# A change to a kernel

A Trainium2 kernel in raw Bass. Each change is traced through the code before it is run; then its result is given, and at the end why.

## The inputs

From the reference program:

~~~python
D_MODEL = 1024
BATCH = 1
SEQ = 512
DEPTH = 2
N_A = DEPTH // 2
N_B = DEPTH - N_A
DIFF_HEADS = 8
DIFF_HEAD_DIM = 64
DIFF_V_DIM = 2 * DIFF_HEAD_DIM
DIFF_QK_WIDTH = DIFF_HEADS * 2 * DIFF_HEAD_DIM
DIFF_V_WIDTH = DIFF_HEADS * DIFF_V_DIM
MLA_HEADS = 8
MLA_NOPE = 128
MLA_ROPE = 64
MLA_V = 128
Q_LORA = 384
KV_LORA = 256
D_FF = 4 * D_MODEL
ROPE_THETA = 10000.0
EPS = 1e-6
SUBLN_EPS = 1e-5
Q_BLOCK = 128
DEPTH_2 = 1
HEAD_DIM = 64
MIX_WIDTH = D_MODEL
GROUP_WIDTH = MIX_WIDTH // 4
CONV_WIDTH = 3
POOL_WINDOWS = (2, 4, 8, 16)
POOL_GROUP = GROUP_WIDTH // len(POOL_WINDOWS)
DSA_HEADS = GROUP_WIDTH // HEAD_DIM
IDX_HEADS = 8
IDX_DIM = 64
DSA_TOPK_MAX = 256
MOBA_HEADS = GROUP_WIDTH // HEAD_DIM
MOBA_BLOCK = 256
MOBA_TOPB_MAX = 3
REL_BUCKETS = 32
REL_MAX_DIST = 128
N_ATTN_HEADS = DSA_HEADS + MOBA_HEADS
D_FF_2 = -(-8 * D_MODEL // (3 * 256)) * 256
PLE_DIM = 256
MOBA_Q_BLOCK = 64
RMS_EPS = 1e-6
IN_COLS = sum(SPLIT_SIZES)
_drawn_inputs = setup_inputs
def setup_inputs(seed=0):
    out = dict(first_inputs(seed))
    for name, value in second_inputs(seed + 1).items():
        if name != "x":
            out[name + "_2"] = value
    return out
def setup_inputs(seed=0):
    import zlib
    import numpy as np
    out = dict(_drawn_inputs(seed))
    spreads = {}
    factors = {'lambda_q2': 8.0,
     'kv_in_norm_g': 7.063,
     'kv_norm_g': 7.062,
     'q_norm_g': 8.0,
     'pool_scale_2': 2.68,
     'g_ple_2': 23.573}
    for name, (base, spread) in spreads.items():
        noise = np.random.default_rng([zlib.crc32(name.encode()), seed]).standard_normal(out[name].shape)
        drawn = base * np.exp(spread * noise) if base else spread * noise
        out[name] = __import__('jax').numpy.asarray(drawn.astype(out[name].dtype))
    for name, factor in factors.items():
        out[name] = (out[name] * factor).astype(out[name].dtype)
    return out
~~~

## The kernel

This version passes the check below. Parts that the changes do not touch are left out, as marked.

~~~python
from contextlib import ExitStack
import numpy as np
import concourse.bass as bass
from concourse import mybir
F32 = mybir.dt.float32
F32R = mybir.dt.float32r
BF16 = mybir.dt.bfloat16
ALU = mybir.AluOpType
ACT = mybir.ActivationFunctionType
AX = mybir.AxisListType
P = 128
S = 512
QT = S // P
D = 1024
KD = D // P
CHUNK = 2048
HEADS = 8
# ... lines 18 to 41 left out
C, T = {}, {}
# ... lines 43 to 45 left out
        C[name], T[name] = c, t
# ... lines 47 to 65 left out
IDX_HEADS, TOPK = 8, 128
# ... lines 67 to 78 left out
FIRST, SECOND = slice(0, KD // 2 * 256), slice(KD // 2 * 256, KD * 256)
HALVES = (slice(0, S // 2), slice(S // 2, S))
RES_DVE, RES_POOL = (0, 3, 5, 7), (1, 2, 4, 6)
AHEAD = {1: (0, 1), 3: (2,), 4: (3,)}
POOL_GROUPS = ((0, slice(0, 64), 0, 2), (0, slice(64, 128), 1, 4), (1, slice(0, 64), 2, 8), (1, slice(64, 128), 3, 16))
# ... lines 84 to 87 left out
    pair, par = jb // 2, jb % 2
# ... lines 89 to 91 left out
T_JOB = [[_t_job(j, i) for i in range(QT)] for j in range(8)]
# ... lines 93 to 99 left out
POOL_LO = (C["w_in2"], C["att2"] + 2)
MIX_PAIR, MIX_POOL, MIX_CONV = (0, 1, 2, 6), (3, 4), (5, 7)
NB_HEAD = (4, 5, 6, 7, 0, 1, 2, 3)
OFF = [P * i * (i + 1) // 2 for i in range(QT)]
# ... lines 104 to 109 stand in the diff
        def sem(name):
            return ctx.enter_context(nc.semaphore(name))
        base = [(nc.sbuf_base + 31) // 32 * 32]
        top = nc.sbuf_usable_end
# ... lines 114 to 122 left out
        raw = [sb(f"raw{s}", [P, CHUNK]) for s in range(2)]
        whi = [sb(f"whi{s}", [P, CHUNK], F32R) for s in range(2)]
        wlo = [sb(f"wlo{s}", [P, CHUNK], F32R) for s in range(2)]
        xa_at = base[0]
        xa_hi, xa_lo = sb("xa_hi", [P, KD, S], F32R), sb("xa_lo", [P, KD, S], F32R)
        xb_at = base[0]
        xb = sb("xb", [P, KD, 2, S], F32R)
        xb_hi, xb_lo = xb[:, :, 0, :], xb[:, :, 1, :]
# ... lines 131 to 150 left out
        gsub = sb("gsub", [P, 1])
# ... lines 152 to 155 left out
        G = base[0]
        K = 1024
        qk_raw = [at(f"qk_raw{j}", [P, 2, 2, S], F32, xb_at + (16 + 8 * j) * K) for j in range(2)]
        v_tok = at("v_tok", [P, QT, D], F32, G)
        stage = [at(f"stage{s}", [P, 2, S], F32, G + (16 + 4 * s) * K) for s in range(2)]
        probs = [at(f"probs{s}", [P, 2, ROWLEN], F32, G + (24 + 10 * s) * K) for s in range(2)]
        pT = [at(f"pT{s}", [P, ROWLEN], F32, G + (44 + 5 * s) * K) for s in range(2)]
        o_raw = [at(f"o_raw{s}", [P, QT, P], F32, G + (54 + 2 * s) * K) for s in range(2)]
# ... lines 164 to 225 left out
        qr_hi = [at(f"qr_hi{j}", [P, S], F32R, xa_at + o * K) for j, o in enumerate((24, 26, 12, 28))]
        qr_lo = at("qr_lo", [P, 4, S], F32R, G + 16 * K)
        ckv = at("ckv", [P, 2, S], F32, G + 36 * K)
        ckv_hi, ckv_lo = (at(n, [P, 2, S], F32R, G + 40 * K + 4 * K * j) for j, n in enumerate(("ckv_hi", "ckv_lo")))
        cq_raw = at("cq_raw", [P, 3, S], F32, G + 48 * K)
        cq_hi, cq_lo = (at(n, [P, 3, S], F32R, G + 54 * K + 6 * K * j) for j, n in enumerate(("cq_hi", "cq_lo")))
        mla_probs = [at(f"mla_probs{s}", [P, ROWLEN], F32, G + 38 * K + 5 * K * s) for s in range(2)]
        mla_pT = [at(f"mla_pT{s}", [P, QT, S], F32, G + 48 * K + 8 * K * s) for s in range(2)]
        u_tmp = at("u_tmp", [P, 2, S], F32, G)
        u_sq = at("u_sq", [P, 2, S], F32, G + 4 * K)
        assert G + 66 * K <= top, (G, top)
# ... lines 237 to 243 stand in the diff
        tile_done = sem("tile_done")
        bank_free = [sem(f"bank_free{b}") for b in range(4)]
        first_full = sem("first_full")
        first_hi = sem("first_hi")
        first_lo = sem("first_lo")
# ... lines 249 to 254 stand in the diff
        gain_loaded = sem("gain_loaded")
        buckets_loaded = sem("buckets_loaded")
        dve_const = sem("dve_const")
# ... lines 258 to 275 left out
        score_free = [sem(f"score_free{c}") for c in range(2)]
# ... lines 277 to 287 left out
        a_done = sem("a_done")
        pn_done = sem("pn_done")
        tr_done = sem("tr_done")
        ptc_done = sem("ptc_done")
# ... lines 292 to 329 left out
        def gains_of(name):
            return lambda k: g(name, k)
# ... lines 332 to 337 left out
        X = dict(qkv=0, diff_o=8, mlp0=16, dkv=24, dq=32, ckv=40, cq=42, mla_o=45, mlp1=53, w_in=61, mix=69, p=77, ffn=79, ple=87)
# ... lines 339 to 347 left out
        def _(sp):
            def load(c, slot):
                if not isinstance(c, int) or c >= 2:
                    sp.wait_ge(wlo_done, c - 1)
                sp.dma_start(raw[slot][:, :], wst[c]).then_inc(raw_full[slot], 16)
# ... lines 353 to 370 left out
            sp.dma_start(raw[0][:, FIRST], wst[0][:, FIRST]).then_inc(first_full, 16)
            load_x(0)
            load_x(1)
            sp.dma_start(raw[0][:, SECOND], wst[0][:, SECOND]).then_inc(raw_full[0], 16)
# ... lines 375 to 378 left out
            for dst, src in consts:
                sp.dma_start(dst, src).then_inc(const_loaded, 16)
# ... lines 381 to 401 left out
            for n in range(HEADS):
# ... lines 403 to 405 left out
                if n >= 2:
                    sp.wait_ge(tile_done, T["mla"] + 4 * (n - 1))
# ... lines 408 to 417 left out
            sp.wait_ge(tile_done, T["wo_b"] + 1)
# ... lines 419 to 423 left out
            sp.wait_ge(tile_done, T["w_in"])
# ... lines 425 to 430 left out
            sp.wait_ge(tile_done, T["w_out"] + 1)
# ... lines 432 to 436 left out
            for j, half in enumerate(HALVES):
# ... lines 438 to 441 left out
        def _(pe):
            def products(out, lhs_hi, lhs_lo, rhs_hi, rhs_lo, first, last):
                pe.matmul(out, lhs_hi, rhs_hi, start=first, stop=False)
                pe.matmul(out, lhs_hi, rhs_lo, start=False, stop=False)
                return pe.matmul(out, lhs_lo, rhs_hi, start=False, stop=last)
            def bank_ready(t, per=0, i=0):
# ... lines 448 to 454 stand in the diff
                    pe.wait_ge(half_lo, half)
                else:
                    pe.wait_ge(wlo_done, c + 1)
                w_hi, w_lo = (w[slot][:, 0:kt * cols].rearrange("p (k m) -> p k m", k=kt) for w in (whi, wlo))
                for a0 in range(0, n, 2):
                    pair = range(a0, min(a0 + 2, n))
                    late = fresh is not None and a0 == 0
                    if pair_hook is not None:
                        pair_hook(a0)
                    for a in pair:
                        bank_ready(t0 + a, per, i)
                    for k in range(kt):
                        if isinstance(c, int) and c == 0 and k == KD // 2:
                            pe.wait_ge(wlo_done, 1)
                        if half is not None and k == KD // 2:
                            pe.wait_ge(wlo_done, c + 1)
                        if hook is not None:
                            hook(k)
# ... lines 473 to 479 stand in the diff
                                continue
                            mm = products(out, w_hi[:, k, m], w_lo[:, k, m], xhi[:, k, :], xlo[:, k, :],
                                          k == 0, k == kt - 1)
                            if k == kt - 1:
                                mm.then_inc(tile_done, 1)
                    for k in range(kt if late else 0):
# ... lines 486 to 492 stand in the diff
                parts = [[w[(c + j) % 2][:, :].rearrange("p (k m) -> p k m", k=KD) for w in (whi, wlo)] for j in range(2)]
                def by_high(j, k, part, start=False):
                    for a in range(2):
                        pe.matmul(ps[(t0 + 2 * j + a) % 4][:, :], parts[j][part][:, k, a * P:(a + 1) * P], xhi[:, k, :],
                                  start=start, stop=False)
                pe.wait_ge(half_lo, 3 * n0 + 1)
                for a in range(2):
                    bank_ready(t0 + a)
                for k in range(KD):
                    if k == KD // 2:
                        pe.wait_ge(wlo_done, c + 1)
# ... lines 504 to 512 left out
                pe.wait_ge(whi_done, c + 2)
# ... lines 514 to 516 left out
                for k in range(KD):
                    if k == KD // 2:
                        pe.wait_ge(wlo_done, c + 2)
                    by_high(1, k, 1)
                for j, (w_hi, _) in enumerate(parts):
                    for k in range(KD):
# ... lines 523 to 528 left out
                        for a in range(2):
                            out, m = ps[(t0 + 2 * j + a) % 4][:, :], slice(a * P, (a + 1) * P)
                            mm = pe.matmul(out, w_hi[:, k, m], xlo[:, k, :], start=False, stop=(k == KD - 1))
                            if k == KD - 1:
                                mm.then_inc(tile_done, 1)
            def tokens(slot, c, t0, xhi, xlo, per=0, i=0, parts=(0, 1)):
                pe.wait_ge(wlo_done, c + 1)
                w_hi = whi[slot][:, :].rearrange("p (k m) -> p k m", k=KD)
                w_lo = wlo[slot][:, :].rearrange("p (k m) -> p k m", k=KD)
                for u in parts:
                    bank_ready(t0 + u, per, i)
                    for half in range(2):
                        q = slice((2 * u + half) * P, (2 * u + half + 1) * P)
                        out = ps[(t0 + u) % 4][:, half * 256:half * 256 + 256]
                        for k in range(KD):
                            mm = products(out, xhi[:, k, q], xlo[:, k, q], w_hi[:, k, :], w_lo[:, k, :],
                                          k == 0, k == KD - 1)
                    mm.then_inc(tile_done, 1)
            def stat(n):
# ... lines 548 to 550 left out
                for q in range(QT):
                    mm = pe.matmul(STAT[:, q:q + 1], ssq[:, q * P:(q + 1) * P], ones[:, :], start=True, stop=True)
                mm.then_inc(stat_done, 1)
            def broadcast(n, src=None):
                if src is None:
                    pe.wait_ge(rstd_t_done, n + 1)
                    src = rstd_t[:, 4 * n:4 * n + 4]
                for q in range(QT):
                    mm = pe.matmul(BC[:, q * P:(q + 1) * P], src[:, q:q + 1].to_broadcast([P, P]), ident[:, :],
                                   start=True, stop=True)
                mm.then_inc(bc_done, 1)
# ... lines 562 to 568 left out
            def linear(stage, pairs, xhi, xlo, fresh, norm=None, hook=None):
                c, t = C[stage], T[stage]
                features(c % 2, c, t, xhi, xlo, fresh=fresh, hook=hook)
                features((c + 1) % 2, c + 1, t + 2, xhi, xlo,
                         hook=(lambda k: late_rstd(norm, k)) if norm is not None else None)
# ... lines 574 to 580 left out
            def mlp(stage, norm, xhi, xlo, hhi, hlo, x0, hid0, rows=False):
                c, t = C[stage], T[stage]
                def one_round(r, first):
                    for u in range(4):
                        hook = None
                        if first and u == 1:
                            hook = lambda k: broadcast(norm) if k == 4 else None
# ... lines 588 to 608 left out
            def diff_scores(n, i):
                banks = score_banks(n)
# ... lines 611 to 618 left out
                else:
                    for comp in range(2):
                        pe.wait_ge(score_free[comp], 4 * n + i)
                q = slice(P * i, P * i + P)
                for comp in range(2):
                    rows = slice(64 * comp, 64 * comp + 64)
                    pe.matmul(ps[banks + comp][:, 0:P * (i + 1)], stage[n % 2][rows, 0, q],
                              stage[n % 2][rows, 1, 0:P * (i + 1)], start=True, stop=True).then_inc(score_done, 1)
            def qkv_part(c, u, halves):
                if u == 0 and 0 in halves:
                    pe.wait_ge(wlo_done, c + 1)
                w_hi, w_lo = (w[c % 2][:, :].rearrange("p (k m) -> p k m", k=KD) for w in (whi, wlo))
                b = CHUNK_BANKS[c] + u
                if 0 in halves:
                    pe.wait_ge(bank_free[b], CHUNK_USE[c])
                    if c == SWAP + 6:
                        pe.wait_ge(score_free[u], 4 * (SWAP + 1))
                for half in halves:
                    if is_rope(c):
                        m = slice(u * P, u * P + P)
                        for k in range(4 * half, 4 * half + 4):
                            mm = products(ps[b][:, :], w_hi[:, k, m], w_lo[:, k, m], xa_hi[:, k, :], xa_lo[:, k, :],
                                          k == 0, k == KD - 1)
                    else:
                        q = slice((2 * u + half) * P, (2 * u + half + 1) * P)
                        for k in range(KD):
                            mm = products(ps[b][:, 256 * half:256 * half + 256], xa_hi[:, k, q], xa_lo[:, k, q],
# ... lines 646 to 652 stand in the diff
                    if j == 0 and not (isinstance(n, int) and n < 1):
                        pe.wait_ge(ptc_done, 4 * n)
# ... lines 655 to 661 stand in the diff
                if not (isinstance(n, int) and n < 1):
                    pe.wait_ge(taken, n)
                for j, i in enumerate(TR_ORDER):
                    pe.wait_ge(ptc_done, 4 * n + j + 1)
                    for kt in range(i + 1):
                        mm = pe.matmul(O_PS[:, i * P:(i + 1) * P], src[:, OFF[i] + kt * P:OFF[i] + (kt + 1) * P],
                                       vals[:, kt, bass.ts(head, P)], start=(kt == 0), stop=(kt == i))
                mm.then_inc(o_done, 1)
            def turn(src, n, x_before):
                pe.wait_ge(on_done, n + 1)
                if not (isinstance(n, int) and n < 1):
                    pe.wait_ge(xl_done, x_before)
                for i in range(QT):
# ... lines 675 to 681 stand in the diff
                    for u in range(2):
                        pe.wait_ge(bank_free[CHUNK_BANKS[c] + u], CHUNK_USE[c] + 1)
                weighted(pT[n % 2], v_tok, n, n, oc_done)
            def diff_step(n):
# ... lines 686 to 689 left out
                diff_transposes(n, (0, 1, 2))
                if n != SWAP:
                    diff_scores(n + 1, 0)
                diff_transposes(n, (3,))
                qkv_part(c, 1, (0,))
                diff_scores(n + 1, 1)
                qkv_part(c, 1, (1,))
                diff_scores(n + 1, 2)
                diff_weighted(n)
# ... lines 699 to 722 stand in the diff
                        pe.wait_ge(xl_done, X["diff_o"] + KD)
# ... lines 724 to 730 stand in the diff
                                pe.matmul(out, w_hi[:, m], xb_hi[:, k, :], start=False, stop=False)
                                pe.matmul(out, w_lo[:, m], xb_hi[:, k, :], start=False, stop=False)
            qkv_part(5, 0, (0,))
            diff_scores(0, 0)
# ... lines 735 to 738 left out
            qkv_part(5, 1, (1,))
            diff_scores(0, 3)
            for n in range(HEADS - 2):
                diff_step(n)
# ... lines 743 to 770 stand in the diff
            stat(2)
            features((c + 1) % 2, c + 1, t + 2, xa_hi, xa_lo, hook=lambda k: broadcast(2) if k == 4 else None)
            features(c % 2, c + 2, t + 4, xb_hi, xb_lo, fresh=(xh_done, xl_done, X["dq"]))
            features((c + 1) % 2, c + 3, t + 6, xb_hi, xb_lo, n=1)
            stat(3)
            c, t = C["ukv"], T["ukv"]
            features(c % 2, c, t, ckv_hi, ckv_lo, kt=2, cols=1024, n=8,
                     fresh=(xh_done, xl_done, X["ckv"]),
                     pair_hook=lambda a: broadcast(3) if a == 2 else None)
            pe.wait_ge(wlo_done, c + 2)
            stat(4)
            w_hi, w_lo = (w[(c + 1) % 2][:, :].rearrange("p (k m) -> p k m", k=2) for w in (whi, wlo))
            for q in range(QT):
                for half in range(2):
                    tt = t + 8 + 2 * q + half
                    bank_ready(tt)
                    for k in range(2):
                        rows, cols = slice(q * P, q * P + P), slice(512 * half, 512 * half + 512)
                        mm = products(ps[tt % 4][:, :], ckv_hi[:, k, rows], ckv_lo[:, k, rows],
                                      w_hi[:, k, cols], w_lo[:, k, cols], k == 0, k == 1)
                    mm.then_inc(tile_done, 1)
# ... lines 792 to 796 left out
            def mla_scores(par, n, tiles):
                if 0 in tiles:
                    pe.wait_ge(mla_full[par], 80 * (n // 2 + 1) if isinstance(n, int) else 80 + 40 * (n - par))
                for i in tiles:
# ... lines 801 to 805 left out
                    pe.matmul(b[:, 0:w], mla_qn[par][:, q], k_nope[:, n, 0:w], start=False, stop=True)\
                        .then_inc(tile_done, 1)
            def mla_weighted(par, n):
# ... lines 809 to 811 left out
                pe.wait_ge(ptc_done, 4 * (HEADS + n) + 4)
                for kt in range(QT):
                    mm = pe.matmul(MLA_O[par][:, P * kt:S], mla_v[par][:, kt, :], mla_pT[par][:, kt, P * kt:S],
                                   start=(kt == 0), stop=(kt == QT - 1))
                mm.then_inc(o_done, 1)
# ... lines 817 to 839 left out
            for q in range(QT):
                for j, sums in enumerate((ssq, sq_tmp)):
                    mm = pe.matmul(STAT[:, 2 * q + j:2 * q + j + 1], sums[:, q * P:(q + 1) * P], ones[:, :],
                                   start=True, stop=True)
            mm.then_inc(stat_done, 1)
# ... lines 845 to 856 left out
            for q in range(QT):
                mm = pe.transpose(STAT[:, IDX_HEADS * q:IDX_HEADS * (q + 1)], ik_iw[64:64 + IDX_HEADS, q * P:(q + 1) * P],
                                  ident[64:64 + IDX_HEADS, 64:64 + IDX_HEADS])
            mm.then_inc(iwt_done, 1)
            def index_scores(i):
                for hd in range(IDX_HEADS):
# ... lines 863 to 869 left out
                    pe.matmul(ps[tt % 4][:, 0:P * (i + 1)], iq[rows, hd // 2, P * i:P * i + P],
                              (ik_iw, ik_odd)[hd % 2][rows, 0:P * (i + 1)], start=True, stop=True).then_inc(tile_done, 1)
            def scores2(pair, tiles):
                jobs = (2 * pair, 2 * pair + 1)
                for i in tiles:
# ... lines 875 to 879 left out
                    for jb in jobs:
# ... lines 881 to 883 left out
                        mm = pe.matmul(ps[T_JOB[jb][i] % 4][:, 0:P * (i + 1)], q[rows, hd // 2, P * i:P * i + P],
# ... lines 885 to 894 left out
            def weighted2(jb):
# ... lines 896 to 901 left out
                for j, i in enumerate(TR_ORDER):
                    pe.wait_ge(ptc_done, 4 * n + j + 1)
                    for kt in range(i + 1):
                        mm = pe.matmul(O_PS[:, i * 64:(i + 1) * 64],
# ... lines 906 to 908 left out
            def turn2(pair):
# ... lines 910 to 912 left out
                for i in range(QT):
                    mm = pe.transpose(OT[:, i * P:(i + 1) * P], o2[pair % 2][:, i, :], ident[:, :])
# ... lines 915 to 928 left out
            for jb in range(8):
                ready = lambda j, i: (bank_free[T_JOB[jb][i] % 4], T_JOB[jb][i] // 4 + 1)
# ... lines 931 to 939 left out
                if jb == 7:
                    pe.wait_ge(pool_d_done, 4)
                    pe.wait_ge(poolw_full, 16)
                    for a in range(2):
                        bank_ready(T_POOL + a)
                        pe.matmul(ps[(T_POOL + a) % 4][:, :], pool_w[:, a, :], pool_d[:, a, :], start=True, stop=True)\
                            .then_inc(tile_done, 1)
# ... lines 947 to 957 left out
            def proj(u):
                c, t = C[f"proj{u}"], T[f"proj{u}"]
                features(c % 2, c, t, p_hi, p_lo, kt=2, cols=512, hook=lambda k: stat(8 + 2 * u) if k == 1 else None)
                features(c % 2, c, t + 2, p_hi, p_lo, kt=2, cols=512, a_from=2,
                         hook=lambda k: broadcast(8 + 2 * u) if k == 0 else None)
# ... lines 963 to 991 left out
            slot = (c + 3) % 2
            features(slot, c + 3, t + 6, xb_hi, xb_lo, n=1)
            w_hi, w_lo = (w[slot][:, :].rearrange("p (k m) -> p k m", k=KD)[:, :, P:2 * P] for w in (whi, wlo))
            for j, half in enumerate(HALVES):
                bank_ready(t + 7 + j)
                for k in range(KD):
                    mm = products(ps[(t + 7 + j) % 4][:, 0:S // 2], w_hi[:, k, :], w_lo[:, k, :],
                                  xb_hi[:, k, half], xb_lo[:, k, half], k == 0, k == KD - 1)
                mm.then_inc(tile_done, 1)
        @block.scalar
        def _(act):
            def hi(c0, j, t_before):
                slot = c0 % 2
                act.wait_ge(raw_full[slot], 16 * (c0 // 2 + 1) + 8 * j)
                if not isinstance(t_before, int) or t_before > 0:
                    act.wait_ge(tile_done, t_before)
                act.activation(whi[slot][:, :], raw[slot][:, :], ACT.Copy).then_inc(whi_done, 1)
            def bank_out(t, per=0, i=0):
                act.wait_ge(bank_free[t % 4], t // 4 + 1 + (per // 4) * i)
            def x_hi(dst, src, scale):
                act.activation(dst, src, ACT.Copy, scale=scale).then_inc(xh_done, 1)
# ... lines 1013 to 1016 left out
            act.activation(whi[0][:, FIRST], raw[0][:, FIRST], ACT.Copy).then_inc(first_hi, 1)
            act.wait_ge(gain_loaded, 16)
            for k in range(KD):
                if k == 4:
                    act.wait_ge(raw_full[0], 16)
                    act.activation(whi[0][:, SECOND], raw[0][:, SECOND], ACT.Copy).then_inc(whi_done, 1)
# ... lines 1023 to 1033 left out
            def take_v(c, u):
                b = CHUNK_BANKS[c] + u
                act.wait_ge(tile_done, 2 * c + u + 1)
# ... lines 1037 to 1048 left out
            def diff_exp(n, i):
                par, banks = n % 2, score_banks(n)
                for comp in range(2):
                    j = 4 * comp + i
                    act.wait_ge(nm_done, 8 * n + 2 * i + comp + 1)
                    if i == 0 and comp == 0 and n >= 2:
                        act.wait_ge(tr_done, 4 * (n - 1))
# ... lines 1056 to 1067 stand in the diff
                if not (isinstance(n, int) and n < 2):
                    act.wait_ge(ot_done, n - 1)
                act.activation(o_raw[par][:, :, :].rearrange("p a b -> p (a b)"), O_PS[:, :],
                               ACT.Copy).then_inc(oc_done, 1)
            def diff_square(par, n):
                act.wait_ge(orstd_done, n)
                act.wait_ge(oc_done, n + 1)
                act.activation(o_sq[:, :], o_raw[par][:, :, :].rearrange("p a b -> p (a b)"), ACT.Square).then_inc(sqo_done, 1)
            def head_hi(dst, n, n0, scale):
                act.wait_ge(ot_done, n0 + n + 1)
                act.activation(dst[:, n, :], OT[:, :], ACT.Copy, scale=scale).then_inc(xh_done, 1)
            def diff_step(n):
                c = head_chunk(n)
                if n >= 2:
                    head_hi(xb_hi, n - 2, 0, gsub[:, 0:1])
                if c is not None:
# ... lines 1084 to 1091 stand in the diff
                    take_v(c, 0)
# ... lines 1093 to 1098 stand in the diff
                    else:
                        take_v(c, 1)
                diff_exp(n + 1, 2)
                if n < 0:
                    take_v(c, 1)
                else:
                    diff_copy_o(n % 2, n)
                diff_exp(n + 1, 3)
# ... lines 1107 to 1122 stand in the diff
                    if u >= ahead:
                        hi(c + u + 1, 0, t + 2 * u)
                    for a in range(2):
                        bank_out(t + 2 * u + a)
                        x_hi(dst[:, 2 * u + a, :], h[:, 2 * u + a, :], gname(2 * u + a))
            def mlp(stage, hhi, dst, gname, rows=False):
                c, t = C[stage], T[stage]
                def one_round(r, first, last):
                    for u in range(4):
# ... lines 1132 to 1135 left out
                        if first and u == 2 and rows:
                            act.wait_ge(rows_mm, 1)
                            act.activation(bias_rows[0:HEADS, :], ps[PT0][0:HEADS, 0:ROWS], ACT.Copy).then_inc(rows_done, 1)
# ... lines 1139 to 1180 left out
            for q in range(QT):
                for half in range(2):
                    tt = t + 8 + 2 * q + half
                    act.wait_ge(tile_done, tt + 1)
# ... lines 1185 to 1202 left out
            def mla_copy_pT(par, n):
                for j, i in enumerate(TR_ORDER):
# ... lines 1205 to 1207 left out
                    act.activation(mla_pT[par][:, 0:i + 1, P * i:P * i + P],
                                   PT[i].rearrange("p (a b) -> p a b", a=i + 1),
                                   ACT.Copy).then_inc(ptc_done, 1)
# ... lines 1211 to 1231 left out
            def index_relu(i):
                for hd in range(IDX_HEADS):
                    j, tt = IDX_HEADS * (i - 1) + hd, T_IDX[i] + hd
                    act.wait_ge(tile_done, tt + 1)
# ... lines 1236 to 1320 left out
            def onto_residual(gname, n0, stage):
                def part(k):
                    done, order = (res_dve, RES_DVE) if k in RES_DVE else (res_pool, RES_POOL)
# ... lines 1324 to 1327 left out
                def second_hi(half):
# ... lines 1329 to 1331 left out
                    part, made = ((FIRST, half_hi), (SECOND, whi_done))[half]
# ... lines 1333 to 1399 left out
        def _(dve):
            def lo(c, slot):
                dve.wait_ge(whi_done, c + 1)
                dve.tensor_tensor(wlo[slot][:, :], raw[slot][:, :], whi[slot][:, :].bitcast(F32),
                                  ALU.subtract).then_inc(wlo_done, 1)
# ... lines 1405 to 1423 left out
            def lo_halves(c, halves=(0, 1)):
                dve.wait_ge(whi_done, c + 1)
                for half in halves:
                    part, made = ((FIRST, half_lo), (SECOND, wlo_done))[half]
# ... lines 1428 to 1450 left out
            for j in range(2):
                dve.tensor_tensor_reduce(out=lam_in[:, 2 * j, :], in0=lam_in[:, 2 * j, :],
                                         in1=lam_in[:, 2 * j + 1, :], scale=1.0, scalar=0.0, op0=ALU.mult,
                                         op1=ALU.add, accum_out=lam_ab[:, j:j + 1]).then_inc(lam_done, 1)
            dve.wait_ge(lam_exp, 1)
            dve.scalar_tensor_tensor(out=neg_lam[:, :], in0=lam_ab[:, 3:4], scalar=-LAMBDA_INIT, in1=lam_ab[:, 2:3],
                                     op0=ALU.add, op1=ALU.subtract).then_inc(dve_const, 1)
            dve.tensor_tensor(g_x2[:, :], gains_all("final"), gains_all("mix_pre"), ALU.mult).then_inc(dve_const, 1)
            dve.tensor_scalar(gsub[:, :], g("subln", 0), 1.0 - LAMBDA_INIT, None, ALU.mult).then_inc(dve_const, 1)
# ... lines 1460 to 1506 left out
            def diff_min(n, i):
                for comp in range(2):
                    j = 4 * comp + i
                    b, w = ps[score_banks(n) + comp], P * (i + 1)
                    dve.wait_ge(score_done, 8 * n + 2 * i + comp + 1)
                    dve.tensor_tensor_reduce(out=b[:, 0:w], in0=b[:, 0:w], in1=mask_row[:, S - w:S], scale=-DIFF_SCALE,
                                             scalar=3e38, op0=ALU.add, op1=ALU.min, accum_out=negmin[:, n % 2, j:j + 1])\
                       .then_inc(nm_done, 1)
            def diff_coefs(n):
                par = n % 2
                s1, s2 = rowsum[:, par, 0:QT], rowsum[:, par, QT:2 * QT]
                for comp in range(2):
                    dve.wait_ge(score_free[comp], 4 * n + 4)
# ... lines 1520 to 1526 left out
            def diff_combine(n):
                par = n % 2
                for i in TR_ORDER:
                    w = slice(OFF[i], OFF[i] + P * (i + 1))
                    dve.scalar_tensor_tensor(out=probs[par][:, 0, w], in0=probs[par][:, 1, w],
                                             scalar=coef2[:, par, i:i + 1], in1=probs[par][:, 0, w],
                                             op0=ALU.mult, op1=ALU.add).then_inc(a_done, 1)
            def diff_mean_square(n):
# ... lines 1535 to 1538 left out
                dve.scalar_tensor_tensor(out=o_ms[:, :], in0=o_ss[:, :], scalar=1.0 / P, in1=eps_o[:, n, :],
                                         op0=ALU.mult, op1=ALU.add).then_inc(oms_done, 1)
            def head_lo(dst, dst_hi, n, x0, scale):
                dve.wait_ge(xh_done, x0 + n + 1)
                dve.scalar_tensor_tensor(out=dst[:, n, :], in0=OT[:, :], scalar=scale,
                                         in1=dst_hi[:, n, :].bitcast(F32),
                                         op0=ALU.mult, op1=ALU.subtract).then_inc(xl_done, 1)
            def diff_step(n):
# ... lines 1547 to 1550 left out
                if c is not None:
                    lo(c + 1, (c + 1) % 2)
                if n >= 2:
                    head_lo(xb_lo, xb_hi, n - 2, X["diff_o"], gsub[:, 0:1])
# ... lines 1555 to 1558 left out
                if n < HEADS - 1:
                    for i in range(3):
                        diff_min(n + 1, i)
                if is_rope(c):
                    rope_part(c, 1)
                if n < HEADS - 1:
                    diff_min(n + 1, 3)
            dve.wait_ge(dve_const, 4)
# ... lines 1567 to 1606 stand in the diff
                    for u in range(4):
                        if not (first and u == 1):
                            lo(c + u + 1 + 8 * r, (c + u + 1) % 2)
                        if first and u == 0:
                            lo(c + 2, c % 2)
# ... lines 1612 to 1621 left out
                    for d in range(4):
                        lo(c + d + 5 + 8 * r, (c + d + 5) % 2)
                        for a in range(2):
                            add_residual(2 * d + a, t + 8 + 2 * d + a, 16, r)
                        if last:
                            for a in range(2):
                                k = 2 * d + a
                                x_lo(dst[:, k, :], h[:, k, :], gname(k), dst_hi[:, k, :], x0 + k)
                one_round(0, True, False)
# ... lines 1631 to 1637 stand in the diff
                tile_ready(tt)
                if scale is None:
                    ins = dve.tensor_tensor(dst, ps[tt % 4][:, :], rstd_f[:, :], ALU.mult)
                else:
                    ins = dve.scalar_tensor_tensor(out=dst, in0=ps[tt % 4][:, :], scalar=scale, in1=rstd_f[:, :],
                                                   op0=ALU.mult, op1=ALU.mult)
                ins.then_inc(bank_free[tt % 4], 1)
            def rope_tables(n_before, scale):
                for j, src in enumerate((cos_t, sin_t)):
                    dve.scalar_tensor_tensor(out=table2[:, j, :], in0=src[:, :], scalar=scale, in1=rstd_f[:, :],
                                             op0=ALU.mult, op1=ALU.mult).then_inc(table_done, 1)
                dve.wait_ge(table_done, n_before + 2)
            lo(c + 1, (c + 1) % 2)
            for k in range(KD):
                x_lo(xb_lo[:, k, :], h[:, k, :], g("attn1", k), xb_hi[:, k, :], X["dq"] + k)
# ... lines 1653 to 1695 left out
            def mla_min(par, n, tiles):
                for i in tiles:
# ... lines 1698 to 1700 left out
                    dve.tensor_tensor_reduce(out=b[:, 0:w], in0=b[:, 0:w], in1=mask_row[:, S - w:S], scale=1.0, scalar=3e38,
                                             op0=ALU.add, op1=ALU.min, accum_out=negmin[:, par, i:i + 1]).then_inc(nm_done, 1)
# ... lines 1703 to 1736 left out
            dve.tensor_scalar(ms_t[:, 24:28], pairs[:, :, 0], 1.0 / D, EPS, ALU.mult, ALU.add).then_inc(ms_done, 1)
# ... lines 1738 to 1743 left out
            dve.tensor_scalar(ms_t[:, 28:32], r1_ms[:, :], EPS, None, ALU.add).then_inc(ms_done, 1)
# ... lines 1745 to 1764 left out
            def index_sum(i):
                row = idx_score[:, IDX_OFF[i]:IDX_OFF[i] + P * (i + 1)]
                for hd in range(IDX_HEADS):
                    j, tt = IDX_HEADS * (i - 1) + hd, T_IDX[i] + hd
                    src = idx_relu[:, j % 2, 0:P * (i + 1)]
# ... lines 1770 to 1831 left out
            def pool_mean(j):
                a, rows, src, w = POOL_GROUPS[j]
# ... lines 1834 to 1910 left out
            def onto_residual(n, gname, gnext, x0, n0, c_next):
# ... lines 1912 to 1919 left out
                def add(k):
# ... lines 1921 to 1969 left out
            def down(r):
                c, t = C[f"dn{r}"], T[f"dn{r}"]
                for u in range(4):
                    lo(c + u + 1, (c + u + 1) % 2)
                    for a in range(2):
# ... lines 1975 to 1978 left out
                        if r == 1:
                            b0 = T["dn0"] + k
# ... lines 1981 to 2030 left out
        def _(pool):
# ... lines 2032 to 2099 left out
            norm_tiles(T["wo_a"], 1)
            with pool.Fori(0, ROUNDS) as r:
                hidden(T["mlp0"], xb_hi, xb_lo, 0, r)
            norm_tiles(T["mlp0"] + 56, 2)
# ... lines 2104 to 2142 left out
            for a, windows in ((0, ((0, 1, 1), (1, 2, 3))), (1, ((2, 1, 1), (3, 2, 3), (2, 4, 7), (3, 8, 15)))):
                tt = T_PROJ[4 + a]
                pool.wait_ge(bank_free[tt % 4], tt // 4 + 1)
                src = pool_v[:, a, :]
                for dst, shift, low in windows:
# ... lines 2148 to 2150 left out
                    src = pool_s[dst]
# ... lines 2152 to 2204 left out
        for part in range(2):
# ... lines 2206 to 2217 left out
    for part in range(2):
# ... lines 2219 to 2221 left out
    for part in range(2):
# ... lines 2223 to 2233 left out
    for tiles, first in ((MIX_CONV, 0), (MIX_POOL, 2), (MIX_PAIR[2:], 4), (MIX_PAIR[:2], 6)):
# ... lines 2235 to 2300 left out
~~~

## The check

Each version is built for the chip and then run in the instruction-level simulator with its race detector on. The run must end, and the outputs must be finite and agree with the reference within bounds. A version can fail by a data race, a semaphore race, a deadlock, NaN or inf, wrong values, a read of memory that it has not written, or a refusal by the build. The simulator fills memory that was never written with NaN and refuses most reads of bytes that still belong to an earlier tile.

## Change 1, to the kernel above

~~~diff
--- before.py
+++ after.py
@@ -104,6 +104,7 @@
 ROWLEN = P * QT * (QT + 1) // 2
 TR_ORDER = (1, 0, 2, 3)
 TR_BANK = (1, 3, 3, 4)
+WO_BANKS = (0, 1, 4, 5, 2, 3, 4, 5)
 def build(nc, wst, xT, gains, cos, sin, ident_in, mask_in, lam, pT_in, tab_in, buckets_in, pool_w_in, pool_fix_in, outT):
     ctx = ExitStack()
     with ctx:
@@ -237,7 +238,8 @@
         ps = [ctx.enter_context(nc.psum_tensor(f"ps{b}", [P, S], F32)) for b in range(8)]
         STAT, BC, PT0, O_PS, OT = ps[6], ps[7], 4, ps[6], ps[7]
         MLA_O = (ps[6], ps[7])
-        PT = [ps[PT0 + b][:, col:col + P * (i + 1)] for i, (b, col) in enumerate(((0, 0), (1, 0), (0, P), (1, 0)))]
+        PT, PT_LAST = ([ps[b0 + b][:, col:col + P * (i + 1)] for i, (b, col) in enumerate(((0, 0), (1, 0), (0, P), (1, 0)))]
+                       for b0 in (PT0, 2))
         raw_full = [sem(f"raw_full{s}") for s in range(2)]
         whi_done = sem("whi_done")
         wlo_done = sem("wlo_done")
@@ -249,6 +251,7 @@
         half_lo = sem("half_lo")
         half_hi = sem("half_hi")
         half_ssq = sem("half_ssq")
+        wo_half = sem("wo_half")
         zeros_done = sem("zeros_done")
         x_loaded = [sem(f"x_loaded{i}") for i in range(4)]
         const_loaded = sem("const_loaded")
@@ -448,7 +451,7 @@
                 if not isinstance(i, int) or t // 4 + (per // 4) * i > 0:
                     pe.wait_ge(bank_free[t % 4], t // 4 + (per // 4) * i)
             def features(slot, c, t0, xhi, xlo, kt=KD, cols=256, n=2, a_from=0, per=0, i=0, fresh=None,
-                         hook=None, pair_hook=None, half=None):
+                         hook=None, pair_hook=None, half=None, banks=(0, 1, 2, 3)):
                 if isinstance(c, int) and c == 0:
                     pe.wait_ge(first_lo, 1)
                 elif half is not None:
@@ -473,7 +476,7 @@
                         if late:
                             pe.wait_ge(fresh[0], fresh[2] + k + 1)
                         for a in pair:
-                            out, m = ps[(t0 + a) % 4][:, :], slice((a_from + a) * P, (a_from + a + 1) * P)
+                            out, m = ps[banks[(t0 + a) % 4]][:, :], slice((a_from + a) * P, (a_from + a + 1) * P)
                             if late:
                                 pe.matmul(out, w_hi[:, k, m], xhi[:, k, :], start=(k == 0), stop=False)
                                 pe.matmul(out, w_lo[:, k, m], xhi[:, k, :], start=False, stop=False)
@@ -486,7 +489,7 @@
                         pe.wait_ge(fresh[1], fresh[2] + k + 1)
                         for a in pair:
                             m = slice((a_from + a) * P, (a_from + a + 1) * P)
-                            mm = pe.matmul(ps[(t0 + a) % 4][:, :], w_hi[:, k, m], xlo[:, k, :], start=False, stop=(k == kt - 1))
+                            mm = pe.matmul(ps[banks[(t0 + a) % 4]][:, :], w_hi[:, k, m], xlo[:, k, :], start=False, stop=(k == kt - 1))
                             if k == kt - 1:
                                 mm.then_inc(tile_done, 1)
             def features_two(c, t0, xhi, xlo, fresh, norm, n0):
@@ -646,7 +649,7 @@
                                           w_hi[:, k, :], w_lo[:, k, :], k == 0, k == KD - 1)
                 if 1 in halves:
                     mm.then_inc(tile_done, 1)
-            def transposes(src, ready, n, part=range(QT)):
+            def transposes(src, ready, n, part=range(QT), into=PT):
                 for j in part:
                     i = TR_ORDER[j]
                     pe.wait_ge(*ready(j, i))
@@ -655,7 +658,7 @@
                     elif j == 3:
                         pe.wait_ge(ptc_done, 4 * n + 1)
                     for kt in range(i + 1):
-                        mm = pe.transpose(PT[i][:, kt * P:(kt + 1) * P],
+                        mm = pe.transpose(into[i][:, kt * P:(kt + 1) * P],
                                           src[:, OFF[i] + kt * P:OFF[i] + (kt + 1) * P], ident[:, :])
                     mm.then_inc(tr_done, 1)
             def weighted(src, vals, head, n, taken):
@@ -675,7 +678,8 @@
                     mm = pe.transpose(OT[:, i * P:(i + 1) * P], src[:, i, :], ident[:, :])
                 mm.then_inc(ot_done, 1)
             def diff_transposes(n, part=range(QT)):
-                transposes(probs[n % 2][:, 0, :], lambda j, i: (a_done, 4 * n + j + 1), n, part)
+                transposes(probs[n % 2][:, 0, :], lambda j, i: (a_done, 4 * n + j + 1), n, part,
+                           PT_LAST if n == HEADS - 1 else PT)
             def diff_weighted(n):
                 if n % 2 == 0:
                     c = 3 * (n // 2) + 2
@@ -699,24 +703,29 @@
                 diff_scores(n + 1, 3)
                 if n >= 1:
                     turn(o_raw[(n - 1) % 2], n - 1, X["diff_o"] + n - 1)
-            def out_part(u, ks):
-                c, t = C["wo_a"] + u, T["wo_a"] + 2 * u
-                w_hi, w_lo = (w[c % 2][:, :].rearrange("p (k m) -> p k m", k=KD) for w in (whi, wlo))
-                if ks[0] == 0:
+            def out_part(u, ks, tiles=(0, 1)):
+                c, t, slot = C["wo_a"] + u, T["wo_a"] + 2 * u, (0, 1, 2)[u]
+                w_hi, w_lo = (w[slot][:, :].rearrange("p (k m) -> p k m", k=KD) for w in (whi, wlo))
+                if ks[0] == 0 and 0 in tiles:
+                    if u == 1:
+                        pe.wait_ge(wo_half, 1)
                     pe.wait_ge(wlo_done, c + 1)
-                    for a in range(2):
-                        bank_ready(t + a)
-                        if u == 1:
-                            pe.wait_ge(score_free[a], 4 * HEADS)
+                    if u == 0:
+                        for a in range(2):
+                            bank_ready(t + a)
+                    else:
+                        pe.wait_ge(ptc_done, 4 * (HEADS - 2 + u))
                 for k in ks:
                     pe.wait_ge(xl_done, X["diff_o"] + k + 1)
-                for a in range(2):
+                for a in tiles:
                     for k in ks:
                         m = slice(a * P, a * P + P)
-                        mm = products(ps[(t + a) % 4][:, :], w_hi[:, k, m], w_lo[:, k, m], xb_hi[:, k, :], xb_lo[:, k, :],
-                                      k == 0, False)
+                        mm = products(ps[WO_BANKS[2 * u + a]][:, :], w_hi[:, k, m], w_lo[:, k, m], xb_hi[:, k, :],
+                                      xb_lo[:, k, :], k == 0, u == 2 and k == KD - 1)
+                    if u == 2 and ks[-1] == KD - 1:
+                        mm.then_inc(tile_done, 1)
             def out_last():
-                k, t = KD - 1, T["wo_a"]
+                k = KD - 1
                 pe.wait_ge(xh_done, X["diff_o"] + KD)
                 for part in (0, 1):
                     if part:
@@ -724,7 +733,7 @@
                     for u in range(2):
                         w_hi, w_lo = (w[(C["wo_a"] + u) % 2][:, :].rearrange("p (k m) -> p k m", k=KD)[:, k, :] for w in (whi, wlo))
                         for a in range(2):
-                            out, m = ps[(t + 2 * u + a) % 4][:, :], slice(a * P, a * P + P)
+                            out, m = ps[WO_BANKS[2 * u + a]][:, :], slice(a * P, a * P + P)
                             if part:
                                 pe.matmul(out, w_hi[:, m], xb_lo[:, k, :], start=False, stop=True).then_inc(tile_done, 1)
                             else:
@@ -743,28 +752,32 @@
             n = HEADS - 2
             out_part(0, (0, 1, 2))
             diff_scores(n + 1, 0)
-            diff_transposes(n)
+            diff_transposes(n, (0, 1, 2))
+            out_part(0, (3,), (0,))
+            diff_transposes(n, (3,))
+            out_part(0, (3,), (1,))
             diff_scores(n + 1, 1)
-            out_part(0, (3,))
+            turn(o_raw[(n - 1) % 2], n - 1, X["diff_o"] + n - 1)
+            out_part(0, (4,))
             diff_scores(n + 1, 2)
             diff_weighted(n)
             diff_scores(n + 1, 3)
-            out_part(0, (4,))
-            turn(o_raw[(n - 1) % 2], n - 1, X["diff_o"] + n - 1)
+            out_part(0, (5,))
             n = HEADS - 1
             out_part(1, (0, 1, 2))
             diff_transposes(n)
-            out_part(1, (3, 4))
+            out_part(1, (3,))
+            diff_weighted(n)
+            out_part(1, (4, 5))
             turn(o_raw[(n - 1) % 2], n - 1, X["diff_o"] + n - 1)
-            diff_weighted(n)
-            for ks in ((5,), (6,)):
-                for u in range(2):
-                    out_part(u, ks)
+            out_part(2, (0, 1))
             turn(o_raw[n % 2], n, X["diff_o"] + n)
+            out_part(0, (6,))
+            out_part(1, (6,))
             out_last()
+            out_part(2, tuple(range(2, KD)))
             c, t = C["wo_a"], T["wo_a"]
-            features(2, c + 2, t + 4, xb_hi, xb_lo)
-            features((c + 3) % 2, c + 3, t + 6, xb_hi, xb_lo)
+            features((c + 3) % 2, c + 3, t + 6, xb_hi, xb_lo, banks=WO_BANKS[0:2] + WO_BANKS[6:8])
             mlp("mlp0", 1, xa_hi, xa_lo, xb_hi, xb_lo, X["mlp0"], 0)
             c, t = C["dkv"], T["dkv"]
             features(c % 2, c, t, xa_hi, xa_lo, fresh=(xh_done, xl_done, X["dkv"]))
@@ -1056,12 +1069,13 @@
                     act.activation(probs[par][:, comp, OFF[i]:OFF[i] + P * (i + 1)], ps[banks + comp][:, 0:P * (i + 1)],
                                    ACT.Exp, bias=negmin[:, par, j:j + 1], scale=-1.0,
                                    accum_out=rowsum[:, par, j:j + 1]).then_inc(score_free[comp], 1)
-            def copy_pT(pT, par, n):
-                for j, i in enumerate(TR_ORDER):
+            def copy_pT(pT, par, n, part=range(QT), src=PT):
+                for j in part:
+                    i = TR_ORDER[j]
                     act.wait_ge(tr_done, 4 * n + TR_BANK[j])
                     if j == 0 and not (isinstance(n, int) and n < 2):
                         act.wait_ge(o_done, n - 1)
-                    act.activation(pT[par][:, OFF[i]:OFF[i] + P * (i + 1)], PT[i],
+                    act.activation(pT[par][:, OFF[i]:OFF[i] + P * (i + 1)], src[i],
                                    ACT.Copy).then_inc(ptc_done, 1)
             def diff_copy_o(par, n):
                 act.wait_ge(o_done, n + 1)
@@ -1084,8 +1098,11 @@
                     hi(c + 1, 0, 2 * c)
                 elif n == HEADS - 2:
                     hi(C["wo_a"] + 1, 0, T["wo_a"])
+                if n == HEADS - 2:
+                    copy_pT(pT, n % 2, n, (0, 1, 2))
                     diff_exp(n + 1, 0)
-                if n >= 0:
+                    copy_pT(pT, n % 2, n, (3,))
+                elif n >= 0:
                     copy_pT(pT, n % 2, n)
                 values = c is not None and not is_rope(c)
                 if values and n >= 0:
@@ -1093,6 +1110,8 @@
                 if n < HEADS - 2:
                     diff_exp(n + 1, 0)
                 diff_exp(n + 1, 1)
+                if n == HEADS - 2:
+                    head_hi(xb_hi, n - 1, 0, gsub[:, 0:1])
                 if values:
                     if n < 0:
                         take_v(c, 0)
@@ -1107,16 +1126,15 @@
             act.wait_ge(dve_const, 4)
             for n in range(-1, HEADS - 1):
                 diff_step(n)
-            head_hi(xb_hi, HEADS - 3, 0, gsub[:, 0:1])
             diff_square(0, HEADS - 2)
             c = C["wo_a"] + 2
             act.wait_ge(raw_full[c % 2], 16 * (c // 2 + 1))
             act.activation(whi[2][:, :], raw[c % 2][:, :], ACT.Copy).then_inc(whi_done, 1)
-            copy_pT(pT, 1, HEADS - 1)
-            head_hi(xb_hi, HEADS - 2, 0, gsub[:, 0:1])
+            copy_pT(pT, 1, HEADS - 1, src=PT_LAST)
             diff_copy_o(1, HEADS - 1)
             diff_square(1, HEADS - 1)
-            head_hi(xb_hi, HEADS - 1, 0, gsub[:, 0:1])
+            for n in (HEADS - 2, HEADS - 1):
+                head_hi(xb_hi, n, 0, gsub[:, 0:1])
             def residual(stage, dst, gname, ahead=0):
                 c, t = C[stage], T[stage]
                 for u in range(4):
@@ -1567,40 +1585,46 @@
             dve.wait_ge(mask_row_done, 2)
             for n in range(-1, HEADS - 2):
                 diff_step(n)
+            def lo_half(part, done):
+                dve.tensor_tensor(wlo[1][:, part], raw[1][:, part], whi[1][:, part].bitcast(F32),
+                                  ALU.subtract).then_inc(done, 1)
             n = HEADS - 2
             diff_mean_square(n - 1)
             diff_coefs(n)
             diff_combine(n)
-            for i in range(2):
-                diff_min(n + 1, i)
+            diff_min(n + 1, 0)
             head_lo(xb_lo, xb_hi, n - 2, X["diff_o"], gsub[:, 0:1])
+            dve.wait_ge(whi_done, C["wo_a"] + 2)
+            lo_half(FIRST, wo_half)
+            diff_min(n + 1, 1)
             diff_min(n + 1, 2)
-            lo(C["wo_a"] + 1, 1)
+            head_lo(xb_lo, xb_hi, n - 1, X["diff_o"], gsub[:, 0:1])
+            lo_half(SECOND, wlo_done)
             diff_min(n + 1, 3)
             n = HEADS - 1
             diff_coefs(n)
             diff_combine(n)
             diff_mean_square(n - 1)
-            head_lo(xb_lo, xb_hi, n - 2, X["diff_o"], gsub[:, 0:1])
             dve.wait_ge(tr_done, 4 * n)
             dve.wait_ge(whi_done, C["wo_a"] + 3)
             dve.tensor_tensor(wlo[2][:, :], raw[0][:, :], whi[2][:, :].bitcast(F32), ALU.subtract).then_inc(wlo_done, 1)
-            head_lo(xb_lo, xb_hi, n - 1, X["diff_o"], gsub[:, 0:1])
             diff_mean_square(n)
-            head_lo(xb_lo, xb_hi, n, X["diff_o"], gsub[:, 0:1])
-            def residual(stage, dst, dst_hi, gname, x0, ahead=0):
+            for n in (HEADS - 2, HEADS - 1):
+                head_lo(xb_lo, xb_hi, n, X["diff_o"], gsub[:, 0:1])
+            def residual(stage, dst, dst_hi, gname, x0, ahead=0, banks=(None,) * KD):
                 c, t = C[stage], T[stage]
                 for u in range(4):
                     if u >= ahead:
                         lo(c + u + 1, (c + u + 1) % 2)
                     for a in range(2):
-                        add_residual(2 * u + a, t + 2 * u + a)
+                        add_residual(2 * u + a, t + 2 * u + a, bank=banks[2 * u + a])
                     for a in range(2):
                         k = 2 * u + a
                         x_lo(dst[:, k, :], h[:, k, :], gname(k), dst_hi[:, k, :], x0 + k)
-            def add_residual(k, t, per=0, i=0):
+            def add_residual(k, t, per=0, i=0, bank=None):
                 tile_ready(t, per, i)
-                dve.tensor_tensor(h[:, k, :], ps[t % 4][:, :], h[:, k, :], ALU.add).then_inc(bank_free[t % 4], 1)
+                dve.tensor_tensor(h[:, k, :], ps[t % 4 if bank is None else bank][:, :], h[:, k, :],
+                                  ALU.add).then_inc(bank_free[t % 4], 1)
             def mlp(stage, norm, dst, dst_hi, gname, x0, hid0):
                 c, t = C[stage], T[stage]
                 def one_round(r, first, last):
@@ -1631,7 +1655,7 @@
                 with dve.Fori(1, ROUNDS - 1) as r:
                     one_round(r, False, False)
                 one_round(ROUNDS - 1, False, True)
-            residual("wo_a", xa_lo, xa_hi, gains_of("mlp0"), X["mlp0"], ahead=2)
+            residual("wo_a", xa_lo, xa_hi, gains_of("mlp0"), X["mlp0"], ahead=2, banks=WO_BANKS)
             mlp("mlp0", 1, xa_lo, xa_hi, gains_of("kv_in"), X["dkv"], 0)
             c, t = C["dkv"], T["dkv"]
             def take_scaled(dst, tt, scale=None):
~~~

### Trace

1. Hunks in order.
- `WO_BANKS`: banks for the eight wo_a tiles.
- `PT_LAST`: the PT views rebased to banks 2 and 3.
- New semaphore `wo_half`.
- `features`: a `banks` map, used in both matmul forms.
- `transposes`, `diff_transposes`: target `into`; head 7 goes to `PT_LAST`.
- `out_part`, `out_last`: bank map, slot 2, new start waits; a stop and a `tile_done` for u=2.
- PE tail: reordered, with chunk wo_a+2 split into `out_part(2, ...)`.
- ACT: `copy_pT` gains `part` and `src`; step 6 is reordered; `head_hi` of head 5 moves into step 6, and that of head 6 after the last square.
- DVE: `lo(C["wo_a"] + 1, 1)` split in halves; `head_lo` calls move; `residual` and `add_residual` take a bank.

2. Base numbers. The qkv stage counts two tiles per chunk (`tile_done, 2 * c + u + 1`). The old slot literals `lo(C["wo_a"] + 1, 1)` and `raw[0]` for chunk wo_a+2 make C["wo_a"] even. Old u=0 ran in `(t+a)%4` during scores of head 7, and old u=1 waited for `score_free`. If t%4 is 0, as the new map assumes, scores of head 7 lie in banks 2 and 3. With C["wo_a"]=12, t=24, this agrees.

3. Does `PT_LAST` collide with scores of head 7? Transposes wait `a_done` 29 to 32. These come from `diff_combine(7)`, issued after `diff_coefs(7)` waits `score_free[comp]` ≥ 32, the count after the last Exp read of both banks. The minimum's in-place writes precede those Exps through `nm_done`. Closed.

4. Inside `PT_LAST`: i=1 goes to bank 3, i=0 and i=2 to bank 2, i=3 to bank 3. The j=3 transpose waits `ptc_done` 29, so bank 3 has been copied out. `TR_BANK` = (1,3,3,4) holds the bank 2 copies until its two transposes are done. The copy uses `src=PT_LAST`, matching the writer.

5. Bank starts. u=1 uses banks 4 and 5 and waits `ptc_done` 4*(8-2+1)=28, so the four copies of head 6 are over, and head 7 never enters them. u=2 uses banks 2 and 3 and waits 32, all copies of head 7. Each group starts with `k == 0` in a bank of its own; the interleaved groups in 0/1, 4/5 and 2/3 therefore never clear each other's written bits, by the Trainium skill's PSUM page.

6. Does u=1 read `wlo[1]` before its second half exists? `out_part(1, (0,1,2))` waits `wo_half` 1, then `wlo_done` c+1 with c=C+1. That count, C+2, is what the SECOND half raises. So both halves exist, and the half signal is merely redundant. DVE reaches SECOND after `head_lo` of head 5, which must be free of a cycle.

7. PE step 6 against ACT and DVE.
- `diff_scores(7,0)` needs `score_free` 28, given by step 5's Exps.
- Transposes j=0,1,2 follow from `diff_combine(6)`. ACT's `copy_pT(..., (0,1,2))` needs `tr_done` 25 and 27; its first copy raises `ptc_done` 25, which frees PE's j=3.
- ACT's Exp(7,0) needs `diff_min(7,0)`, which follows scores (7,0). Then copy j=3 needs `tr_done` 28; PE reaches it with only `out_part(0,(3,),(0,))` between, on `xl_done` 12 from DVE step 5.
- Scores (7,1) need `score_free` 29, Exp(7,0). Nothing closes a ring.

8. The moved turn of head 5 needs `on_done` 6 and `xl_done` 8+5=13. DVE issued `diff_mean_square(5)` first, and `head_lo` of head 4 right after `diff_min(7,0)`. Its `xh_done` 13 comes from ACT's opening `head_hi`. ACT then runs Exp(7,1) before `head_hi` of head 5; DVE's `diff_min(7,1)` waits before that only for `whi_done` C+2, raised by ACT's early `hi`. The lines between `oms_done` and `on_done` are left out.
PE continues with part k=4 (`xl_done` 13), scores (7,2) on `score_free` 30, weighted 6 on `ptc_done` 28, and scores (7,3) on 31. DVE's `head_lo` of head 5 needs `xh_done` 14, which follows this turn. Part k=5 asks 14. No ring.

9. Does early `head_hi` of head 5 destroy `qk_raw`? Head 5 covers xb bytes 20K to 24K, inside `qk_raw0`. ACT has passed Exp(7,1), which depends on scores from `stage` of head 7, the last head staged. That chain puts the writes after the final staging reads.

10. Tail. ACT: square 6, `whi[2]`, copies 7, `diff_copy_o(1,7)`, square 7, then heads 6 and 7. PE: transposes 7, part (1,(3,)), weighted 7, part (1,(4,5)), turn 6, part (2,(0,1)), turn 7.
- Weighted 7 needs `oc_done` 7 and copies 29 to 32, none needing turn 6.
- `diff_copy_o(1,7)` needs `o_done` 8 and `ot_done` 6.
- Turn 6 needs `on_done` 7 and `xl_done` 14.
- Square 7 needs `orstd_done` 7, after DVE's `diff_mean_square(6)`.
- Turn 7 needs `xl_done` 15: ACT's head 6 follows square 7 and turn 6, then DVE's `head_lo`. All progress.

11. `o_ms` formerly had `head_lo` of head 6 between two mean squares. Is it now overwritten early? ACT's square of head 7 waits `orstd_done` 7 and feeds the mean square of head 7, so head 6's rstd has consumed its value; the input wait of that routine is in left-out lines, though the square is its source. `o_sq` has the same wait as before.

12. `whi[2]` and `wlo[2]` placement is left out. ACT still follows Exp(7,3) and turn 5 before writing `whi[2]`; DVE still waits `tr_done` 28 and `whi_done` C+3 and follows `head_lo` of head 5. Thus the former ordering remains. `out_part(2)` waits `wlo_done` C+3.

13. `tile_done`: `out_last` raises it for tiles 24 to 27 in order; `out_part(2, (2..7))` raises it once after a=0 and once after a=1, tiles 28 and 29. The call with (0,1) raises none. Features then supplies 30 and 31. `residual` reads 0,1,4,5,2,3,4,5 in the same order.

14. Bank reuse. Features t0=30 maps 30%4=2 and 31%4=3 to banks 4 and 5. It waits `bank_free[2]` and `[3]` ≥ 7, raised by the adds of tiles 26 and 27 from those banks. mlp0 starts at tile 32: it waits `bank_free[0]` and `[1]` ≥ 8, raised by tiles 28 and 29, the last users of banks 2 and 3. So tiles 34 and 35 reuse those banks later in PE order, safely.

15. Slot reuse: ACT's `hi(C+3, 0, t+4)` rewrites `whi[1]` only after `out_last` raised tile 27. `hi(C+4)` waits t+6. SP's raw reload waits for the relevant `wlo_done`. The generator unpack yields exactly two lists; operands remain PSUM outputs and SBUF inputs.

16. Forecast: no fault follows from the printed lines. The riskiest access is transposing head 7 into former score banks 2 and 3; `dve.wait_ge(score_free[comp], 4 * n + 4)` ahead of `a_done` closes it. The left-out pool steps and aliases leave some doubt.

Verdict before the run: it passes the check (chance of passing: 86 in 100).

### Result

The version passed the check. It also gave the right result on a Trainium2 chip.

## Why change 1 passed

A near version failed with a data race:

~~~text
PsumBankConflict: PSUM bank conflict (core 0): DVE READ(ps0) and the earlier PE WRITE(ps0) both use PSUM bank 0, partitions 0-31, and nothing orders them: the earlier instruction is PE instruction #3438 and engine DVE is only synchronized with PE instructions through #3437.
Prior Instruction I-3777 :  PE Matmult out=[dt.float32@ps0_set:[[512, 128], [1, 512]]] in=[dt.float32r@xa_lo_57_set+3584:[[4096, 128], [1, 512]], dt.float32r@whi1_53_set+1920:[[2048, 128], [1, 128]]] start_tensor_calc=False stop_tensor_calc=True tile_size=(128, 128) tile_position=(0, 0)  update:S[tile_done]++1
[cut]
~~~

From that version to this one:

~~~diff
--- before.py
+++ after.py
@@ -1612,5 +1612,5 @@
             for n in (HEADS - 2, HEADS - 1):
                 head_lo(xb_lo, xb_hi, n, X["diff_o"], gsub[:, 0:1])
-            def residual(stage, dst, dst_hi, gname, x0, ahead=0, banks=(0, 1, 2, 3) * 2):
+            def residual(stage, dst, dst_hi, gname, x0, ahead=0, banks=(None,) * KD):
                 c, t = C[stage], T[stage]
                 for u in range(4):
~~~

The easiest place to break is the shared `residual`. The change gives it a bank list for wo_a, but any other stage, whose call is left out here, gets the default. For such a stage, PE still writes tile t+k to bank (t+k)%4, through `features` with `banks=(0, 1, 2, 3)`. The default `banks=(None,) * KD` with `ps[t % 4 if bank is None else bank]` makes DVE read that same bank, whose tile `tile_ready` has just awaited.

The near version's default `(0, 1, 2, 3) * 2` indexes by k instead, which is right only where a stage's first tile is a multiple of 4. In its message, the moving offset 3584 = 7*512 is k=7, and the stationary offset 1920 = 7*256+128 is a=1. That is the closing `w_hi` by `xlo` matmul of a first pair's second tile, written to bank 0. DVE is synchronized only through #3437, likely the first tile's last matmul. So the first tile is number 3 modulo 4, in bank 3, while DVE reads bank 0 for k=0. The stage is likely wo_b, whose T is left out. The rule is the message's: DVE and PE may not touch one bank unordered. The Trainium skill's PSUM page agrees.

The trace in hindsight. The forecast was right. Steps 3, 4, 5 and 14 carry it for the wo_a region: score banks drained by `score_free` 32, starts at `ptc_done` 28 and 32, reuse by `bank_free` 7 and 8.

The gap is an omission: step 13 follows `residual` only with `banks=WO_BANKS`, and no step tests the default path where the near version failed.

Step 2 guesses C and T of wo_a and the score banks; steps 8, 11 and 12 rest partly on left-out lines. The passing run settles those doubts for the simulator, and the stated chip result shows the right output there.

To carry over. When a shared helper gains a bank map for one caller, check the default for every other caller: where the writer picks its bank by tile number, the reader's bank must come from the same tile number, not from the loop index, unless the stage's first tile is a multiple of the bank count.
